# A change to a kernel

A Trainium2 kernel in raw Bass. Each change is traced through the code before it is run; then its result is given, and at the end why.

## The inputs

From the reference program:

~~~python
D_MODEL = 1024
BATCH = 1
SEQ = 128
DEPTH = 4
DEC_BATCH = 1
DEC_SEQ = 128
PAST_LEN = 128
GRID_W = 64
N_MIXERS = 3
N_DN = (DEPTH + 2) // 3
N_SC = (DEPTH + 1) // 3
N_NA = DEPTH // 3
N_DENSE = (DEPTH + 1) // 2
N_MOE = DEPTH // 2
DN_DK = 128
DN_DV = 128
DN_HEADS = D_MODEL // DN_DK
DN_CONV = 3
DN_CHUNK = 64
SC_CONV = 3
NA_HD = 64
NA_HEADS = D_MODEL // NA_HD
WIN_H = 8
WIN_W = 16
NA_QB = WIN_W
NA_KB = 2 * WIN_W
D_FF = 2816
N_EXPERTS = 8
TOP_K = 2
D_FF_EXPERT = 1408
EPS = 1e-6
NEG_INF = -1e30
kernel_name = "hybrid_diffusion_trunk_step"
~~~

## The kernel

This version passes the check below. Parts that the changes do not touch are left out, as marked.

~~~python
from contextlib import ExitStack
import numpy as np
import concourse.bass as bass
from concourse import mybir
ALU = mybir.AluOpType
ACT = mybir.ActivationFunctionType
AX = mybir.AxisListType
F32 = mybir.dt.float32
P = 128
DM = 1024
KC = DM // P
T = 128
# ... lines 13 to 17 left out
DFF, DFE, NE, TOP_K = 2816, 1408, 8, 2
# ... lines 19 to 22 left out
SLOTS = 11
SLOT = 3072
SCR = 3
LEV = 6
HB = 64
# ... lines 28 to 34 stand in the diff
C_CAP = C_RK + NE * NE
NCONST = C_CAP + 2 * P
def shape_constants():
    c = np.zeros((P, NCONST), np.float32)
# ... lines 39 to 79 left out
class Plan:
    def __init__(self):
        self.first, self.slot, self.before, self.arrived = [], [], [], []
        self.scratch, self.scratch_before, self.moe_slot, self.moe_before = {}, {}, {}, {}
        self.ada = {}
        holder, landed, ptr, held, k = [None] * SLOTS, [0] * SLOTS, 0, [], 0
        def add(n, dmas):
# ... lines 87 to 122 left out
PLAN = Plan()
DN_LAYERS = [l for l in range(DEPTH) if KIND[l] == "dn"]
def trunk(nc, a, outs):
    y_p, y_s, new_dn, new_k, new_v = outs
    with ExitStack() as ctx:
# ... lines 128 to 134 left out
        cst = sb("cst", [P, NCONST])
# ... lines 136 to 140 left out
        tick = sb("tick", [P, 1])
        work = sb("work", [P, 10240])
        wab = sb("wab", [P, KC, 32])
        rout = sb("rout", [P, KC, NE])
# ... lines 145 to 151 stand in the diff
        tri = [cst[:, C_TF:C_TF + P], cst[:, C_TB:C_TB + P]]
        blk64 = cst[:, C_BLK:C_BLK + P]
        identc = cst[:, C_IDC:C_IDC + HB]
        def level(l):
            v = cst[:, C_LEV + 2 * l * HB:C_LEV + (2 * l + 2) * HB].rearrange("p (d n) -> p d n", d=2)
            return v[:, :, None, :].to_broadcast([P, 2, 2, HB])
        def wk(off, *dims):
            n = int(np.prod(dims))
            assert off + n <= 10240
            v = work[:, off:off + n]
            if len(dims) == 1:
                return v
            names = "abcd"[:len(dims)]
            return v.rearrange("p (%s) -> p %s" % (" ".join(names), " ".join(names)),
                               **dict(zip(names, dims)))
# ... lines 167 to 176 left out
        W1, W2, W3, W4 = 2048, 4096, 6144, 8192
        xtok = wk(0, 2, DM)
        prow = wk(2048, 9, P)
        gate_s = wk(W1, 3, NT)
# ... lines 181 to 203 stand in the diff
        qT, kT, zT = wk(W1, KC, NT), wk(W2, KC, NT), wk(W3, KC, NT)
        vtok = wk(W4, H, 2, P)
        ktok = hT[:, 0:4, :].rearrange("p a b -> p (a b)").rearrange("p (h n) -> p h n", h=H)
        na_bias = wk(W3, NH, P)
# ... lines 208 to 215 left out
        kv_out, y_out = sem("kv_out"), sem("y_out")
        unit_done = sem("unit_done")
        p_pro, p_ss, p_gu, p_ab, p_at = (sem("p_" + n) for n in ("pro", "ss", "gu", "ab", "at"))
# ... lines 219 to 223 left out
        d_chain, d_pro, d_x, d_h, d_prod, d_act, d_mix, d_conv, d_l2, d_vt, d_kt, d_ct = (
# ... lines 225 to 227 left out
        d_dec, d_qd, d_m, d_r0, d_v = (sem("d_" + n) for n in ("dec", "qd", "m", "r0", "v"))
        d_loc, d_max, d_p, d_pt = (sem("d_" + n) for n in ("loc", "max", "p", "pt"))
        a_chain, a_pro, a_sq, a_rs, a_h, a_pj, a_sl, a_silu, a_l2sq, a_l2n, a_l2r, a_gate = (
            sem("a_" + n) for n in ("chain", "pro", "sq", "rs", "h", "pj", "sl", "silu", "l2sq", "l2n", "l2r", "gate"))
        a_dec, a_qe, a_ut, a_y, a_z, a_o = (sem("a_" + n) for n in ("dec", "qe", "ut", "y", "z", "o"))
        a_cp, a_exp, a_pt, a_mix = (sem("a_" + n) for n in ("cp", "exp", "pt", "mix"))
# ... lines 234 to 242 stand in the diff
        SL0 = {0: 0, 3: 12}
        L20 = {0: 0, 2: 12, 3: 20}
        VT0, KT0 = {0: 0, 2: 4, 3: 8}, {0: 0, 2: 2, 3: 4}
# ... lines 246 to 251 left out
        GATE, UP, GATE_D, UP_D = [0, 4, 6], [1, 5, 7], 2, 3
        PG, PU = [0, 2, 0], [1, 3, 1]
# ... lines 254 to 258 left out
        def spread(pairs, x, n):
            at = n * pairs + x
# ... lines 261 to 263 left out
        def sv(i, *dims):
            n = int(np.prod(dims))
            v = sm[:, i, 0:n]
            if len(dims) == 1:
                return v
            names = "abcd"[:len(dims)]
            return v.rearrange("p (%s) -> p %s" % (" ".join(names), " ".join(names)),
                               **dict(zip(names, dims)))
        DTB, EXPA, U_, BCP, MAX0, AU, EX, LN1, EB, G_, B1, BETA, GC, TG, EG, KD, NEG_EG, BKD = range(18)
        LG, CMB, MX4, GQ, SEL, MX = range(18, 24)
# ... lines 274 to 284 left out
        def ROWS512(l, core=False):
# ... lines 286 to 300 left out
        def _(sp):
# ... lines 302 to 304 left out
            done = [0]
# ... lines 306 to 324 left out
            def panel(n, w, n0, width):
                slot_free(n)
                dst = ring[:, PLAN.slot[n], 0:KC * width].rearrange("p (k n) -> p k n", k=KC)
# ... lines 328 to 341 left out
            for l in range(DEPTH):
# ... lines 343 to 381 left out
                if l % 2 == 0:
# ... lines 383 to 385 left out
                    with sp.Fori(1, DFF // DFE) as it:
                        for j in range(SLOTS):
                            sp.wait_ge(unit_done, it * SLOTS + (n0 + j - SLOTS + 1))
                            dense(it, j)
                else:
                    for j in range(SLOTS):
                        if PLAN.moe_before[l][j]:
# ... lines 393 to 399 stand in the diff
                            if j in GU_FREE:
                                sp.wait_ge(moe["p_gu"], (done[0] + r) * 6 + GU_FREE[j])
                            else:
                                sp.wait_ge(moe["p_dn"], (done[0] + r) * 4 + DN_FREE[j])
# ... lines 404 to 411 left out
        def _(po):
# ... lines 413 to 433 left out
            def dn_states(l):
# ... lines 435 to 440 left out
                for h in range(H):
                    po.wait_ge(a_o, H * i + h + 1)
                    po.dma_start(new_dn[0, j, :, h].rearrange("d k v -> k d v"), STG(l, h % 2)) \
# ... lines 444 to 468 stand in the diff
                po.dma_start(rpb_sb[3 * h:3 * h + 3, 48:79], a["na_rpb"][0, h, WIN_H - 2:WIN_H + 1, :]) \
                    .then_inc(rpb_in, 16)
            po.wait_ge(rpb_in, 16 * NH)
            po.dma_start(rpad.rearrange("r (c u) -> r c u", u=127),
                         rpb_sb[0:48, None, :].to_broadcast([48, GRID_W, 127])).then_inc(rpb_rows, 16)
# ... lines 474 to 502 left out
        def _(pe):
            def mm(out, lhsT, rhs, start=True, stop=True, **kw):
                return pe.matmul(out, lhsT, rhs, start=start, stop=stop, **kw)
# ... lines 506 to 537 left out
            def norm(s):
                for k in range(KC):
                    if k % 2 == 0:
# ... lines 541 to 546 stand in the diff
                for c in range(2):
                    for k in range(KC):
                        if s is not None and c == 0:
                            pe.wait_ge(d_h, 8 * s + k + 1)
                            pe.wait_ge(a_h, 8 * s + k + 1)
# ... lines 552 to 565 left out
            def deltanet(l):
# ... lines 567 to 645 left out
                    def f(h, p, hd, X, Y, Z):
                        pe.wait_ge(a_ut, nth(hd, lev - 1, LEV))
                        for c, r in blocks():
                            ins = mm(ps[r, X, HB * c:HB * c + HB], AT(l, p)[r, c, r], UT(l, p)[r, 0, c, :])
                        ins.then_inc(p_w, 1)
                    return f
                def s_ut(lev):
                    def f(h, p, hd, X, Y, Z):
                        pe.wait_ge(d_m, nth(hd, lev - 1, LEV - 1))
                        last = lev == LEV - 1
                        if not last:
                            for c, r in blocks():
                                mm(utps(Y, 0, c, r), UT(l, p)[r, 1, c, :], MW(l, p)[r, c, :], False, False,
                                   skip_group_check=True)
                        for c, r in blocks():
                            ins = mm(utps(Y, 1, c, r), MW(l, p)[r, c, :], UT(l, p)[r, 1, c, :], False, last,
                                     skip_group_check=True)
                        ins.then_inc(p_ut, 1)
# ... lines 664 to 711 left out
            def shortconv(l):
                u = PLAN.first[l]["in"]
                for n in range(12):
                    j, part = n // 3, n % 3
# ... lines 716 to 798 left out
                        scores(j + 1)
                    values(j)
                pe.wait_ge(a_mix, KC)
# ... lines 802 to 814 stand in the diff
                        g, k = m // 2, 4 * (m % 2) + c
                        ins = pe.transpose(ps[:, 4 + m, c * P:(c + 1) * P], hT[:, k, g * P:(g + 1) * P], ident)
# ... lines 817 to 834 stand in the diff
                    return ring[:, PLAN.moe_slot[l][j], 0:KC * width].rearrange("p (k n) -> p k n", k=KC)
                def down_rows(c):
                    j, at = (GATE_D + c, KC * DW) if c < 2 else (8 + (c - 2) // 3, (c - 2) % 3 * DM)
                    return ring[:, PLAN.moe_slot[l][j], at:at + DM]
                def landed(q, j):
                    pe.wait_ge(moe_in[j], q * (32 if j in (GATE_D, UP_D) else 16)
                               + (32 if j in (GATE_D, UP_D) else 16))
# ... lines 842 to 869 left out
                def down(q, s, first):
# ... lines 871 to 877 left out
                    for c in range(3 * s, min(3 * s + 3, 11)):
                        w = down_rows(c)
                        for b in range(STEPS):
                            x = P * (c % 3) + BLK * b if s < 3 else P * (c - 9) + CAP
                            lhsT = ma_T[:, s if s < 3 else b, x:x + BLK]
                            for g in range(4):
                                ins = mm(ps[BLK * g:BLK * (g + 1), 4 + b // 2, QUARTER * (b % 2):QUARTER * (b % 2 + 1)],
# ... lines 885 to 890 stand in the diff
                    turn(q, 0)
                    down(q, 0, first)
                    gate_up(q, 2, first)
                    turn(q, 1)
                    down(q, 1, first)
                    pe.wait_ge(moe["d_g"], q + (i + 2))
                    gather(0)
                    gather(1)
                    turn(q, 2)
                    down(q, 2, first)
                    down(q, 3, first)
                pe.wait_ge(moe["a_ht"], 2 * i + 2)
                pe.wait_ge(moe["d_ht"], 2 * i + 2)
                pe.wait_ge(moe["d_g"], q0 + (i + 1))
# ... lines 905 to 915 stand in the diff
                    pe.wait_ge(moe["d_yt"], 2 * i + g + 1)
                    for k in range(KC):
                        ins = pe.transpose(ps[:, 2 * g + k // 4, (k % 4) * P:(k % 4 + 1) * P],
                                           y_tok[:, g, k * P:(k + 1) * P], ident)
# ... lines 920 to 979 left out
        def _(act):
            chained = [0]
            def link(ins):
                chained[0] += 1
                ins.then_inc(a_chain, 1)
                act.wait_ge(a_chain, chained[0])
            def f(out, in_, fn, **kw):
                return act.activation(out, in_, fn, **kw)
# ... lines 988 to 1026 left out
            def deltanet(l):
# ... lines 1028 to 1063 left out
                def s_ut(lev):
                    def g(h, p, hd, X, Y):
                        act.wait_ge(p_ut, nth(hd, lev, LEV))
                        first = 256 if lev == LEV - 1 else 0
                        last = 256 if lev == 0 else 512
# ... lines 1069 to 1137 left out
            done = [0]
            def experts(l):
                i, q0 = l // 2, done[0]
                act.wait_ge(moe["d_lg"], i + 1)
                f(sv(CMB, 16), sv(CMB, 16), ACT.Exp).then_inc(moe["a_lg"], 1)
                for m in range(0, 4, 2):
                    act.wait_ge(moe["p_ht"], 4 * i + m + 1)
# ... lines 1145 to 1151 stand in the diff
                        act.wait_ge(moe["d_act"], q * 3 + s)
                    f(mg_s[0:CAP, DW:GW], ps[0:CAP, PG[s], DW:GW], ACT.Silu)
                    f(mg_s[:, 0:DW], ps[:, PG[s], 0:DW], ACT.Silu).then_inc(moe["a_silu"], 1)
                def turned(q, s, first):
                    act.wait_ge(moe["p_tr"], q * 3 + (s + 1))
                    if not first:
                        act.wait_ge(moe["p_dn"], q * 4)
                    f(ma_T[:, s, 0:2 * P + CAP], ps[:, 6, 0:2 * P + CAP], ACT.Copy).then_inc(moe["a_at"], 1)
# ... lines 1160 to 1171 stand in the diff
                    q = q0 + r
                    if not first:
                        output(q - 1)
                    gated(q, 0, first)
                    if not first:
                        store(q - 1, r - 1)
                    gated(q, 1, first)
                    turned(q, 0, first)
                    gated(q, 2, first)
# ... lines 1181 to 1200 stand in the diff
                    act.wait_ge(p_gu, it * SLOTS + (c0 + j + 1))
                    if not first or j >= 3:
                        act.wait_ge(d_act, it * SLOTS + (c0 + j - last_in(j) + 1))
                    f(gate_s[:, j % 3, :], ps[:, FB[j % 3], 0:NT], ACT.Silu).then_inc(a_silu, 1)
# ... lines 1205 to 1215 left out
        def _(dve):
            chained = [0]
            def link(ins):
                chained[0] += 1
                ins.then_inc(d_chain, 1)
                dve.wait_ge(d_chain, chained[0])
            tt, ts, stt, cp = dve.tensor_tensor, dve.tensor_scalar, dve.scalar_tensor_tensor, dve.tensor_copy
# ... lines 1223 to 1294 left out
            def deltanet(l):
# ... lines 1296 to 1348 left out
                def col(k, d, g, h):
                    n = (2 * d + g) * H + h
                    return sv(k, 32)[:, n:n + 1]
# ... lines 1352 to 1385 left out
                    def f(h, p, hd, X, Y, Z):
                        dve.wait_ge(p_w, nth(hd, lev - 1, LEV - 1))
                        tt(four(MW(l, p)), ps[:, X, 0:4 * HB].rearrange("p (d g n) -> p d g n", d=2, g=2), level(lev),
                           ALU.mult).then_inc(d_m, 1)
# ... lines 1390 to 1395 left out
                done = 0
                for h0 in range(0, H, 2):
                    for x, step in enumerate(steps):
                        for p in range(2):
                            step(h0 + p, p, H * i + h0 + p, 2 + 2 * p, 3 + 2 * p, 6 + p)
                        if l == 0:
# ... lines 1402 to 1407 left out
                            done = now
# ... lines 1409 to 1438 left out
            def attention(l):
# ... lines 1440 to 1463 left out
                def local(j):
# ... lines 1465 to 1471 left out
                    mx = sv(MX4, 32)[:, 8 * p:8 * p + 4]
# ... lines 1473 to 1486 left out
                for j in range(KC):
                    if j + 1 < KC:
                        local(j + 1)
                    weigh(j)
                    dve.wait_ge(p_pt, j + 1)
                    cp(PT(j % 2)[:, 1, :], ps[:, 5, 0:384]).then_inc(d_pt, 1)
# ... lines 1493 to 1499 stand in the diff
                other = lg[:, :, None, :].to_broadcast(shape)
                own = lg[:, :, :, None].to_broadcast(shape)
                tt(rk[:, 0], other, own, ALU.is_gt)
                link(tt(rk[:, 1], other, own, ALU.is_equal))
                lower = cst[:, C_RK:C_RK + 64].rearrange("p (e f) -> p e f", e=NE)
# ... lines 1505 to 1508 left out
                sel, mx = sv(SEL, 16), sv(MX, 4)
                dve.tensor_reduce(sel, rk[:, 0].rearrange("p g e f -> p (g e) f"), AX.X, ALU.add)
                link(dve.tensor_reduce(mx[:, 0:2], lg, AX.X, ALU.max))
                ts(sel, sel, float(TOP_K), None, ALU.is_lt).then_inc(moe["d_sel"], 1)
                dve.wait_ge(moe["d_sel"], i + 1)
                tt(e, lg, mx[:, 0:2, None].to_broadcast([P, 2, NE]), ALU.subtract).then_inc(moe["d_lg"], 1)
                dve.wait_ge(moe["a_lg"], i + 1)
# ... lines 1516 to 1578 stand in the diff
                dve.tensor_reduce(hi_lo[:, :, 0], col_v, AX.X, ALU.max)
                dve.tensor_reduce(hi_lo[:, :, 1], col_v, AX.X, ALU.add)
                link(dve.tensor_reduce(w_hi_lo[:, :, 1], col_w, AX.X, ALU.add))
# ... lines 1582 to 1586 left out
                ts(rows_at, hi_lo, -1.0, None, ALU.add).then_inc(moe["d_idx"], 1)
            def experts(l):
                i, q0 = l // 2, done[0]
# ... lines 1590 to 1608 stand in the diff
                    if not first:
                        dve.wait_ge(moe["p_tr"], q * 3 + (s - 2))
                    tt(ma_s[0:CAP, s, DW:GW], mg_s[0:CAP, DW:GW], ps[0:CAP, PU[s], DW:GW], ALU.mult)
                    tt(ma_s[:, s, 0:DW], mg_s[:, 0:DW], ps[:, PU[s], 0:DW], ALU.mult).then_inc(moe["d_act"], 1)
                def body(r, first):
                    q = q0 + r
                    if not first:
# ... lines 1616 to 1638 stand in the diff
                    for b in range(4):
                        dve.wait_ge(moe["p_yt"], 4 * i + 2 * g + b // 2 + 1)
                        for k in (2 * b, 2 * b + 1):
# ... lines 1642 to 1692 left out
~~~

## The check

Each version is built for the chip and then run in the instruction-level simulator with its race detector on. The run must end, and the outputs must be finite and agree with the reference within bounds. A version can fail by a data race, a semaphore race, a deadlock, NaN or inf, wrong values, a read of memory that it has not written, or a refusal by the build. The simulator fills memory that was never written with NaN and refuses most reads of bytes that still belong to an earlier tile.

## Change 1, to the kernel above

~~~diff
--- before.py
+++ after.py
@@ -28,7 +28,10 @@
 CAP, BLK, GW, DW = 96, 32, 384, 256
 STEPS, QUARTER = 3, 256
 EXTRA = 5
+NARROW = NE - 1
 COLS = NE + EXTRA + 1
+RND = NE + EXTRA
+CAND = 3 * NE
 KIND = ["dn", "sc", "na", "dn"]
 C_ID, C_ONE, C_TF, C_TB, C_BLK, C_NAM, C_IDC, C_LEV = 0, 128, 256, 384, 512, 640, 768, 832
 C_RK = C_LEV + LEV * 2 * HB
@@ -145,7 +148,7 @@
         arow = sb("arow", [P, 32])
         sm = sb("sm", [P, 24, 32])
         ps = ctx.enter_context(nc.psum_tensor("ps", [P, 8, 512], F32))
-        y_rows = nc.dram_tensor("y_rows", ((NE + EXTRA) * CAP, DM), F32, kind="Internal").ap()
+        y_rows = nc.dram_tensor("y_rows", (RND * P, DM), F32, kind="Internal").ap()
         rpad = nc.dram_tensor("rpb_rows", (NH * 3, GRID_W * 127), F32, kind="Internal").ap()
         ident = cst[:, C_ID:C_ID + P]
         ones = cst[:, C_ONE:C_ONE + P]
@@ -181,23 +184,26 @@
         act_s = wk(W1 + 768, 3, NT)
         rstd = wk(W1 + 1536, NT)
         h_tok = wk(0, 2, DM)
-        xg = wk(2048, KC, CAP)
-        ma_s, ma_T, mg_s = wk(2816, STEPS, GW), wk(3968, STEPS, GW), wk(5120, GW)
-        y_e = wk(5504, STEPS, QUARTER)
-        G_sel = wk(6272, 2, CAP)
-        y_hi, y_lo, y_tok = wk(0, 2, DM), wk(2048, 2, DM), wk(4096, 2, DM)
-        iota = wk(7680, P)
-        rk = wk(6464, 2, 2, NE * NE).rearrange("p a b (e f) -> p a b e f", e=NE)
-        slotv, combv, cand = wk(7808, 2, COLS), wk(7836, 2, COLS), wk(7864, 2, 2 * NE)
-        over = wk(7896, 2 * NE)
-        place, before_e = wk(7912, 2 * NE), wk(6720, 2, NE * NE).rearrange("p a (e f) -> p a e f", e=NE)
-        pick, picked = wk(7928, EXTRA, 2 * NE), wk(6848, 2, EXTRA * 2 * NE)
-        col_v, col_w = wk(8008, 2, COLS), wk(8036, 2, COLS)
-        hi_lo, w_hi_lo = wk(8064, 2, 2), wk(8068, 2, 2)
-        experts_f = wk(8072, COLS)
-        rows_at = wk(8086, 2, 2).bitcast(mybir.dt.uint32)
-        order_e = wk(8090, COLS).bitcast(mybir.dt.int32)
-        rounds = wk(8132, 1).bitcast(mybir.dt.int32)
+        xg = wk(2048, KC, P)
+        ma_s, ma_T, mg_s = wk(3072, STEPS, GW), wk(4480, STEPS, GW), wk(5888, GW)
+        ma_sd, ma_Td = wk(4224, DW), wk(5632, DW)
+        y_e, y_w = wk(6272, STEPS, QUARTER), wk(6272, DM)
+        G_sel = wk(7296, 2, P)
+        y_lo, y_hi, y_tok = wk(7552, 2, DM), wk(0, 2, DM), wk(2048, 2, DM)
+        pick, picked = wk(7552, RND, CAND), wk(7864, 2, RND * CAND)
+        rk = wk(8488, 2, 2, NE * NE).rearrange("p a b (e f) -> p a b e f", e=NE)
+        before_e = wk(8744, 2, NE * NE).rearrange("p a (e f) -> p a e f", e=NE)
+        raw, cand, where, taken = wk(8872, 2, NE), wk(8888, 2, CAND), wk(8936, CAND), wk(8960, CAND)
+        count, top_e, cap_e, is_top = wk(8984, NE), wk(8992, 1), wk(8993, NE), wk(9001, NE)
+        comb_c = wk(9009, 2, CAND)
+        iota = wk(9600, P)
+        slotv, combv = wk(9728, 2, COLS), wk(9756, 2, COLS)
+        col_v, col_w = wk(9784, 2, COLS), wk(9812, 2, COLS)
+        hi_lo, w_hi_lo = wk(9840, 2, 2), wk(9844, 2, 2)
+        experts_f, cap_r = wk(9848, COLS), wk(9862, COLS)
+        rows_at = wk(9876, 2, 2).bitcast(mybir.dt.uint32)
+        order_e = wk(9880, COLS).bitcast(mybir.dt.int32)
+        rounds = wk(9894, 1).bitcast(mybir.dt.int32)
         sc_b, sc_c = wk(W1, 2, 2, NT), wk(W1 + 1024, 2, 2, NT)
         sc_cu = wk(W2, 2, 2, 2, 130)
         sc_y = wk(W3, 2, 2, NT)
@@ -234,9 +240,10 @@
         o_z, filled = sem("o_z"), sem("filled")
         moe_in = [sem(f"moe_in{x}") for x in range(SLOTS)]
         moe = {n: sem(f"m_{n}") for n in
-             ("p_gu", "p_tr", "p_dn", "p_ga", "p_ht", "p_rt", "p_yt",
-              "a_silu", "a_at", "a_y", "a_xg", "a_ht", "a_lg", "a_hi",
-              "d_act", "d_y", "d_g", "d_xg", "d_ht", "d_sel", "d_np", "d_lg", "d_idx", "d_yt", "y_out", "o_all", "y_in0", "y_in1")}
+             ("p_gu", "p_tr", "p_dn", "p_ga", "p_ht", "p_rt", "p_yt", "p_gd", "p_td",
+              "a_silu", "a_at", "a_y", "a_xg", "a_ht", "a_lg", "a_lo", "a_sd", "a_td",
+              "d_act", "d_y", "d_g", "d_xg", "d_ht", "d_sel", "d_np", "d_lg", "d_idx", "d_yt", "d_ad", "y_out", "o_all", "o_but",
+              "lo_in", "hi_in0", "hi_in1")}
         ctx.enter_context(nc.allow_non_contiguous_dma("weight panels and small parameters"))
         PE_STEPS, AT_STEP = 16, [0, 1, 3, 5, 7, 9, 11, 14]
         PJ0 = {0: 0, 1: 16, 2: 24, 3: 36}
@@ -393,7 +400,8 @@
                             free(*PLAN.moe_before[l][j])
                         expert(0, j)
                     sp.wait_ge(moe["d_np"], l // 2 + 1)
-                    n_more = sp.value_load(rounds[0:1, 0:1], min_val=NE - 1, max_val=NE - 1 + EXTRA)
+                    n_last = sp.value_load(rounds[0:1, 0:1], min_val=1, max_val=1 + EXTRA)
+                    n_more = sp.snap(n_last + (NARROW - 1))
                     with sp.Fori(0, n_more) as r:
                         e = sp.value_load(order_e[0:1, bass.ds(r + 1, 1)], min_val=0, max_val=NE - 1)
                         for j in (0, 1, 4, 5, 2, 3, 6, 7, 8, 9, 10):
@@ -444,25 +452,29 @@
                         .then_inc(state_out[h % 2], 16)
             dn_small(0)
             po.memset(tick[0:1, :], 0.0).then_inc(moe["y_out"], 64)
-            for x in range(4):
-                po.dma_start(y_rows[NE * CAP + 120 * x:NE * CAP + 120 * (x + 1), :], a["x_prompt"][0, 0:120, :]) \
-                    .then_inc(filled, 16)
+            for x in range(EXTRA):
+                po.dma_start(y_rows[P * (NE + x):P * (NE + x + 1), :], a["x_prompt"][0]).then_inc(filled, 16)
             done = [0]
             def experts(l):
                 i, q0 = l // 2, done[0]
                 po.wait_ge(moe["d_np"], i + 1)
-                n_more = po.value_load(rounds[0:1, 0:1], min_val=NE - 1, max_val=NE - 1 + EXTRA)
-                done[0] = po.snap(q0 + n_more + 1)
+                n_last = po.value_load(rounds[0:1, 0:1], min_val=1, max_val=1 + EXTRA)
+                done[0] = po.snap(q0 + n_last + NARROW)
+                def fetch(dst, x, landed):
+                    for g in range(2):
+                        po.indirect_dma_start(dst[:, g, :], None, y_rows,
+                                              bass.IndirectOffsetOnAxis(ap=rows_at[:, g, x:x + 1], axis=0)) \
+                            .then_inc(landed[g], 16)
+                po.wait_ge(moe["y_out"], done[0] * 64)
+                po.tensor_tensor(tick[0:1, :], iota[0:1, 0:1], iota[0:1, 0:1], ALU.mult).then_inc(moe["o_but"], 1)
+                po.wait_ge(moe["d_idx"], i + 1)
+                po.wait_ge(moe["o_but"], i + 1)
+                po.wait_ge(filled, 16 * EXTRA)
+                fetch(y_lo, 1, [moe["lo_in"]] * 2)
                 po.wait_ge(moe["y_out"], done[0] * 64 + 64)
                 po.tensor_tensor(tick[0:1, :], iota[0:1, 0:1], iota[0:1, 0:1], ALU.mult).then_inc(moe["o_all"], 1)
-                po.wait_ge(moe["d_idx"], i + 1)
                 po.wait_ge(moe["o_all"], i + 1)
-                po.wait_ge(filled, 64)
-                for g in range(2):
-                    for dst, x in ((y_hi, 0), (y_lo, 1)):
-                        po.indirect_dma_start(dst[:, g, :], None, y_rows,
-                                              bass.IndirectOffsetOnAxis(ap=rows_at[:, g, x:x + 1], axis=0)) \
-                            .then_inc(moe[f"y_in{g}"], 16)
+                fetch(y_hi, 0, [moe["hi_in0"], moe["hi_in1"]])
             po.memset(rpb_sb[0:48, :], 0.0).then_inc(o_z, 1)
             po.wait_ge(o_z, 1)
             for h in range(NH):
@@ -541,6 +553,8 @@
                         pe.wait_ge(a_sq, 4 * s + k // 2 + 1)
                     ins = mm(ps[:, 7, 0:NT], ones, hT[:, k, :], k == 0, k == KC - 1)
                 ins.then_inc(p_ss, 1)
+                for _ in range(6):
+                    mm(ps[:, 6, 0:2 * P], ident, cst[:, C_TF:C_TF + 2 * P])
             def project(n, b, rhs, s=None):
                 arrive(n)
                 w = ring[:, PLAN.slot[n], 0:KC * 256].rearrange("p (k n) -> p k n", k=KC)
@@ -802,13 +816,14 @@
             done = [0]
             def experts(l):
                 s, i, q0 = 2 * l + 1, l // 2, done[0]
-                pe.wait_ge(d_h, 8 * s + 8)
-                pe.wait_ge(a_h, 8 * s + 8)
+                mm(ps[:, 3, P:2 * P], ones, tri[0])
                 pe.wait_ge(small_in, SMALL[l] + (16 if l == 3 else 0))
-                for g in range(2):
-                    for k in range(KC):
+                for k in range(KC):
+                    pe.wait_ge(d_h, 8 * s + k + 1)
+                    pe.wait_ge(a_h, 8 * s + k + 1)
+                    for g in range(2):
                         ins = mm(ps[:, 2, 8 * g:8 * g + 8], hT[:, k, g * P:(g + 1) * P], rout[:, k, :],
-                                 k == 0, k == KC - 1)
+                                 k == 0 and g == 0, k == KC - 1, skip_group_check=True)
                 ins.then_inc(moe["p_rt"], 1)
                 for m in range(4):
                     for c in range(4):
@@ -817,18 +832,15 @@
                     ins.then_inc(moe["p_ht"], 1)
                 pe.wait_ge(moe["d_sel"], i + 1)
                 sel = sv(SEL, 2, NE)
-                mm(ps[:, 3, 0:8], tri[0], sel[:, 0, :])
-                mm(ps[:, 3, 8:16], tri[0], sel[:, 1, :], True, False)
-                mm(ps[:, 3, 8:16], ones, sel[:, 0, :], False, True)
-                mm(ps[:, 3, 16:24], ones, sel[:, 0, :], True, False)
-                mm(ps[:, 3, 16:24], ones, sel[:, 1, :], False, True)
-                mm(ps[:, 3, P:2 * P], ones, tri[0]).then_inc(moe["p_rt"], 1)
-                pe.wait_ge(moe["d_np"], i + 1)
+                mm(ps[:, 3, 0:16], tri[0], sv(SEL, 16), True, False, skip_group_check=True)
+                mm(ps[:, 3, 8:16], ones, sel[:, 0, :], False, True, skip_group_check=True).then_inc(moe["p_rt"], 1)
+                mm(ps[:, 6, 16:24], ones, sel[:, 0, :], True, False)
+                mm(ps[:, 6, 16:24], ones, sel[:, 1, :], False, True).then_inc(moe["p_rt"], 1)
                 def gather(half):
                     for c in range(4):
                         k = 4 * half + c
                         for g in range(2):
-                            ins = mm(ps[:, 7 - 5 * half, c * CAP:(c + 1) * CAP], h_tok[:, g, k * P:(k + 1) * P],
+                            ins = mm(ps[:, 7 - 5 * half, c * P:(c + 1) * P], h_tok[:, g, k * P:(k + 1) * P],
                                      G_sel[:, g, :], g == 0, g == 1)
                     ins.then_inc(moe["p_ga"], 1)
                 def weights(j, width):
@@ -885,6 +897,68 @@
                                          lhsT, w[:, QUARTER * g:QUARTER * (g + 1)], c == 0 and b % 2 == 0, c == 10,
                                          skip_group_check=True)
                     ins.then_inc(moe["p_dn"], 1)
+                def whole(q, j, bank, at, width):
+                    landed(q, j)
+                    w = weights(j, width)
+                    for k in range(KC):
+                        ins = mm(ps[:, bank, at:at + width], xg[:, k, :], w[:, k, :], k == 0, k == KC - 1)
+                    return ins
+                def gate_up_wide(q, s):
+                    if s == 0:
+                        pe.wait_ge(moe["a_xg"], q + (i + 1))
+                        pe.wait_ge(moe["d_xg"], q + (i + 1))
+                    if s == 2:
+                        pe.wait_ge(moe["d_act"], q * 3 + 1)
+                    whole(q, GATE[s], PG[s], 0, GW).then_inc(moe["p_gu"], 1)
+                    whole(q, UP[s], PU[s], 0, GW).then_inc(moe["p_gu"], 1)
+                def turn_wide(q, s):
+                    pe.wait_ge(moe["d_act"], q * 3 + (s + 1))
+                    if s > 0:
+                        pe.wait_ge(moe["a_at"], q * 3 + s)
+                    if s == 2:
+                        pe.wait_ge(moe["a_td"], q - (7 * i + 6))
+                    for c in range(3):
+                        ins = pe.transpose(ps[:, 6, c * P:(c + 1) * P], ma_s[:, s, c * P:(c + 1) * P], ident)
+                    ins.then_inc(moe["p_tr"], 1)
+                def turn_last(q):
+                    pe.wait_ge(moe["d_ad"], q - (7 * i + 6))
+                    pe.wait_ge(moe["a_at"], q * 3 + 2)
+                    for c in range(2):
+                        ins = pe.transpose(ps[:, 6, c * P:(c + 1) * P], ma_sd[:, c * P:(c + 1) * P], ident)
+                    ins.then_inc(moe["p_td"], 1)
+                def down_wide(q, s):
+                    if s < 3:
+                        pe.wait_ge(moe["a_at"], q * 3 + (s + 1))
+                    else:
+                        pe.wait_ge(moe["a_td"], q - (7 * i + 6))
+                    if s == 0:
+                        pe.wait_ge(moe["a_y"], q)
+                        pe.wait_ge(moe["d_y"], q)
+                    for j in {0: (8,), 1: (9,), 2: (10,), 3: ()}[s]:
+                        landed(q, j)
+                    for c in range(3 * s, min(3 * s + 3, 11)):
+                        w = down_rows(c)
+                        lhsT = ma_T[:, s, P * (c % 3):P * (c % 3 + 1)] if s < 3 else ma_Td[:, P * (c - 9):P * (c - 8)]
+                        for x in range(2):
+                            ins = mm(ps[:, 4 + x, :], lhsT, w[:, 512 * x:512 * x + 512], c == 0, c == 10)
+                    ins.then_inc(moe["p_dn"], 1)
+                def wide(q):
+                    gate_up_wide(q, 0)
+                    gate_up_wide(q, 1)
+                    turn_wide(q, 0)
+                    down_wide(q, 0)
+                    whole(q, GATE_D, 7, 0, DW)
+                    whole(q, UP_D, 7, DW, DW).then_inc(moe["p_gd"], 1)
+                    gate_up_wide(q, 2)
+                    turn_wide(q, 1)
+                    down_wide(q, 1)
+                    turn_last(q)
+                    pe.wait_ge(moe["d_g"], q + (i + 2))
+                    gather(0)
+                    gather(1)
+                    turn_wide(q, 2)
+                    down_wide(q, 2)
+                    down_wide(q, 3)
                 def body(q, first):
                     gate_up(q, 0, first)
                     gate_up(q, 1, first)
@@ -905,11 +979,13 @@
                 gather(0)
                 gather(1)
                 body(q0, True)
+                with pe.Fori(1, NARROW) as r:
+                    body(q0 + r, False)
                 pe.wait_ge(moe["d_np"], i + 1)
-                n_more = pe.value_load(rounds[0:1, 0:1], min_val=NE - 1, max_val=NE - 1 + EXTRA)
-                with pe.Fori(0, n_more) as r:
-                    body(q0 + 1 + r, False)
-                done[0] = pe.snap(q0 + n_more + 1)
+                n_last = pe.value_load(rounds[0:1, 0:1], min_val=1, max_val=1 + EXTRA)
+                with pe.Fori(0, n_last) as r:
+                    wide(q0 + NARROW + r)
+                done[0] = pe.snap(q0 + n_last + NARROW)
                 pe.wait_ge(moe["a_xg"], done[0] + (i + 1))
                 pe.wait_ge(moe["d_xg"], done[0] + (i + 1))
                 for g in range(2):
@@ -1145,7 +1221,7 @@
                     f(h_tok[:, m // 2, 0:512], ps[:, 4 + m, :], ACT.Copy).then_inc(moe["a_ht"], 1)
                 def tokens(q):
                     act.wait_ge(moe["p_ga"], q * 2 + (2 * i + 1))
-                    f(xg[:, 0:4, :].rearrange("p k n -> p (k n)"), ps[:, 7, 0:4 * CAP], ACT.Copy).then_inc(moe["a_xg"], 1)
+                    f(xg[:, 0:4, :].rearrange("p k n -> p (k n)"), ps[:, 7, :], ACT.Copy).then_inc(moe["a_xg"], 1)
                 def gated(q, s, first):
                     act.wait_ge(moe["p_gu"], q * 6 + (2 * s + 1))
                     if not first or s > 0:
@@ -1160,12 +1236,12 @@
                 def output(q):
                     act.wait_ge(moe["p_dn"], q * 4 + 4)
                     act.wait_ge(moe["y_out"], q * 64 + 64)
-                    f(y_e[:, 0:2, :].rearrange("p b n -> p (b n)"), ps[:, 4, :], ACT.Copy).then_inc(moe["a_y"], 1)
+                    f(y_w[:, 0:512], ps[:, 4, :], ACT.Copy).then_inc(moe["a_y"], 1)
                 def store(q, r):
                     act.wait_ge(moe["a_y"], q + 1)
                     act.wait_ge(moe["d_y"], q + 1)
                     for x in range(4):
-                        act.dma_start(y_rows[bass.ds(r * CAP, CAP), QUARTER * x:QUARTER * (x + 1)]
+                        act.dma_start(y_rows[bass.ds(r * P, CAP), QUARTER * x:QUARTER * (x + 1)]
                                       .rearrange("(b t) n -> t b n", b=STEPS), y_e[BLK * x:BLK * (x + 1)]) \
                             .then_inc(moe["y_out"], 16)
                 def body(r, first):
@@ -1181,20 +1257,58 @@
                     turned(q, 1, first)
                     tokens(q + 1)
                     turned(q, 2, first)
+                def store_wide(q, r):
+                    act.wait_ge(moe["a_y"], q + 1)
+                    act.wait_ge(moe["d_y"], q + 1)
+                    for x in range(4):
+                        act.dma_start(y_rows[bass.ds(r * P + BLK * x, BLK), :], y_w[BLK * x:BLK * (x + 1), :]) \
+                            .then_inc(moe["y_out"], 16)
+                def gated_wide(q, s):
+                    act.wait_ge(moe["p_gu"], q * 6 + (2 * s + 1))
+                    if s == 2:
+                        act.wait_ge(moe["d_ad"], q - (7 * i + 6))
+                    else:
+                        act.wait_ge(moe["d_act"], q * 3 + s)
+                    f(mg_s, ps[:, PG[s], 0:GW], ACT.Silu).then_inc(moe["a_silu"], 1)
+                def turned_wide(q, s):
+                    act.wait_ge(moe["p_tr"], q * 3 + (s + 1))
+                    act.wait_ge(moe["p_dn"], q * 4)
+                    f(ma_T[:, s, :], ps[:, 6, 0:GW], ACT.Copy).then_inc(moe["a_at"], 1)
+                def wide(r, after_narrow):
+                    q = q0 + r
+                    output(q - 1)
+                    gated_wide(q, 0)
+                    (store if after_narrow else store_wide)(q - 1, r - 1)
+                    gated_wide(q, 1)
+                    turned_wide(q, 0)
+                    act.wait_ge(moe["p_gd"], q - (7 * i + 6))
+                    act.wait_ge(moe["d_act"], q * 3 + 2)
+                    f(mg_s[:, 0:DW], ps[:, 7, 0:DW], ACT.Silu).then_inc(moe["a_sd"], 1)
+                    gated_wide(q, 2)
+                    turned_wide(q, 1)
+                    act.wait_ge(moe["p_td"], q - (7 * i + 6))
+                    act.wait_ge(moe["p_dn"], q * 4)
+                    f(ma_Td, ps[:, 6, 0:DW], ACT.Copy).then_inc(moe["a_td"], 1)
+                    tokens(q + 1)
+                    turned_wide(q, 2)
                 tokens(q0)
                 body(0, True)
+                with act.Fori(1, NARROW) as r:
+                    body(r, False)
+                wide(NARROW, True)
                 act.wait_ge(moe["d_np"], i + 1)
-                n_more = act.value_load(rounds[0:1, 0:1], min_val=NE - 1, max_val=NE - 1 + EXTRA)
-                with act.Fori(0, n_more) as r:
-                    body(r + 1, False)
-                last = act.snap(q0 + n_more)
+                n_last = act.value_load(rounds[0:1, 0:1], min_val=1, max_val=1 + EXTRA)
+                with act.Fori(1, n_last) as r:
+                    wide(r + NARROW, False)
+                last = act.snap(q0 + n_last + (NARROW - 1))
                 done[0] = act.snap(last + 1)
                 output(last)
-                store(last, n_more)
+                store_wide(last, n_last + (NARROW - 1))
                 act.wait_ge(moe["d_idx"], i + 1)
+                act.wait_ge(moe["lo_in"], 32 * (i + 1))
                 for g in range(2):
-                    act.wait_ge(moe[f"y_in{g}"], 32 * (i + 1))
-                    f(y_hi[:, g, :], y_hi[:, g, :], ACT.Copy, scale=w_hi_lo[:, g, 0:1]).then_inc(moe["a_hi"], 1)
+                    ins = f(y_lo[:, g, :], y_lo[:, g, :], ACT.Copy, scale=w_hi_lo[:, g, 1:2])
+                ins.then_inc(moe["a_lo"], 1)
             def ffn(l):
                 c0 = FFN0[l]
                 def unit(it, j, first):
@@ -1493,7 +1607,7 @@
             done = [0]
             def routing(l):
                 i = l // 2
-                dve.wait_ge(moe["p_rt"], 2 * i + 1)
+                dve.wait_ge(moe["p_rt"], 3 * i + 1)
                 lg, e = sv(LG, 2, NE), sv(CMB, 2, NE)
                 link(cp(sv(LG, 16), ps[:, 2, 0:16]))
                 shape = [P, 2, NE, NE]
@@ -1516,63 +1630,83 @@
                 link(tt(sv(CMB, 16), sv(CMB, 16), sel, ALU.mult))
                 link(dve.tensor_reduce(mx[:, 2:4], e, AX.X, ALU.add))
                 link(dve.reciprocal(mx[:, 2:4], mx[:, 2:4]))
-                dve.memset(slotv[:, :, NE:COLS], -1.0)
-                link(dve.memset(combv[:, :, NE:COLS], 0.0))
-                tt(combv[:, :, 0:NE], e, mx[:, 2:4, None].to_broadcast([P, 2, NE]), ALU.mult)
-                dve.wait_ge(moe["p_rt"], 2 * i + 2)
-                link(tt(slotv[:, :, 0:NE], ps[:, 3, 0:16].rearrange("p (g e) -> p g e", g=2),
-                        sv(SEL, 2, NE), ALU.mult))
-                link(ts(slotv[:, :, 0:NE], slotv[:, :, 0:NE], -1.0, None, ALU.add))
-                link(ts(iota, ps[:, 3, P:2 * P], -1.0, None, ALU.add))
+                ts(iota, ps[:, 3, P:2 * P], -1.0, None, ALU.add)
+                dve.memset(slotv[:, :, RND:COLS], -1.0)
+                dve.memset(combv[:, :, RND:COLS], 0.0)
+                for x in range(3):
+                    ins = tt(comb_c[:, :, NE * x:NE * (x + 1)], e, mx[:, 2:4, None].to_broadcast([P, 2, NE]), ALU.mult)
+                dve.wait_ge(moe["p_rt"], 3 * i + 2)
+                link(tt(raw, ps[:, 3, 0:16].rearrange("p (g e) -> p g e", g=2), sv(SEL, 2, NE), ALU.mult))
+                link(ts(raw, raw, -1.0, None, ALU.add))
+                for g in range(2):
+                    ins = ts(G_sel[:, g, :], iota, raw[:, g, 0:1], None, ALU.is_equal)
+                ins.then_inc(moe["d_g"], 1)
                 for m in range(1, 4, 2):
                     dve.wait_ge(moe["p_ht"], 4 * i + m + 1)
                     cp(h_tok[:, m // 2, 512:1024], ps[:, 4 + m, :]).then_inc(moe["d_ht"], 1)
             def overflow(l):
                 i = l // 2
-                both = [P, 2, NE]
+                dve.wait_ge(moe["p_rt"], 3 * i + 3)
+                link(cp(count, ps[:, 6, 16:24]))
+                es = iota[:, 0:NE]
+                link(stt(taken[:, 0:NE], count, float(NE), es, ALU.mult, ALU.subtract))
+                link(dve.tensor_reduce(top_e, taken[:, 1:NE], AX.X, ALU.max))
+                link(ts(is_top, taken[:, 0:NE], top_e, None, ALU.is_equal))
+                link(dve.memset(is_top[:, 0:1], 0.0))
+                link(tt(cap_e, is_top, es, ALU.mult))
+                link(dve.tensor_reduce(top_e, cap_e, AX.X, ALU.add))
+                link(ts(cap_e, es, top_e, None, ALU.is_gt))
+                link(tt(where[:, 0:NE], es, cap_e, ALU.subtract))
+                link(ts(cap_e, where[:, 0:NE], -1.0, float(NARROW), ALU.mult, ALU.add))
+                link(tt(cap_e, cap_e, is_top, ALU.mult))
+                link(tt(where[:, 0:NE], where[:, 0:NE], cap_e, ALU.add))
+                link(ts(cap_e, is_top, float(P - CAP), float(CAP), ALU.mult, ALU.add))
+                link(tt(count, count, cap_e, ALU.subtract))
+                dve.memset(taken[:, 0:NE], 1.0)
                 for x in range(2):
-                    ts(over[:, NE * x:NE * (x + 1)], ps[:, 3, 16:24], float(CAP * (x + 1)) + 0.5, None, ALU.is_gt)
-                    ins = ts(cand[:, :, NE * x:NE * (x + 1)], slotv[:, :, 0:NE], float(1 - CAP * (x + 1)), None, ALU.add)
-                link(ins)
+                    ts(taken[:, NE * (x + 1):NE * (x + 2)], count, float(P * x) + 0.5, None, ALU.is_gt)
+                ts(cand[:, :, 0:NE], raw, 1.0, None, ALU.add)
+                link(tt(cand[:, :, NE:2 * NE], raw, cap_e[:, None, :].to_broadcast([P, 2, NE]), ALU.subtract))
+                ts(cand[:, :, 2 * NE:CAND], cand[:, :, NE:2 * NE], float(1 - P), None, ALU.add)
+                link(ts(cand[:, :, NE:2 * NE], cand[:, :, NE:2 * NE], 1.0, None, ALU.add))
                 lower = cst[:, C_RK:C_RK + 64].rearrange("p (e f) -> p e f", e=NE)
                 for x in range(2):
-                    ins = tt(before_e[:, x], over[:, None, NE * x:NE * (x + 1)].to_broadcast([P, NE, NE]), lower, ALU.mult)
+                    ins = tt(before_e[:, x], taken[:, None, NE * (x + 1):NE * (x + 2)].to_broadcast([P, NE, NE]), lower,
+                             ALU.mult)
                 link(ins)
                 mx = sv(MX, 4)
-                dve.tensor_reduce(place, before_e.rearrange("p a e f -> p (a e) f"), AX.X, ALU.add)
-                dve.tensor_reduce(mx[:, 0:1], over[:, 0:NE], AX.X, ALU.add)
-                link(dve.tensor_reduce(mx[:, 1:2], over, AX.X, ALU.add))
-                link(ts(place[:, NE:2 * NE], place[:, NE:2 * NE], mx[:, 0:1], None, ALU.add))
-                shape = [P, EXTRA, 2 * NE]
-                link(tt(pick, place[:, None, :].to_broadcast(shape), iota[:, 0:EXTRA, None].to_broadcast(shape),
+                dve.tensor_reduce(where[:, NE:CAND], before_e.rearrange("p a e f -> p (a e) f"), AX.X, ALU.add)
+                dve.tensor_reduce(mx[:, 0:1], taken[:, NE:2 * NE], AX.X, ALU.add)
+                link(dve.tensor_reduce(mx[:, 1:2], taken[:, NE:CAND], AX.X, ALU.add))
+                link(ts(where[:, 2 * NE:CAND], where[:, 2 * NE:CAND], mx[:, 0:1], None, ALU.add))
+                link(ts(where[:, NE:CAND], where[:, NE:CAND], float(NE), None, ALU.add))
+                shape = [P, RND, CAND]
+                link(tt(pick, where[:, None, :].to_broadcast(shape), iota[:, 0:RND, None].to_broadcast(shape),
                         ALU.is_equal))
-                link(tt(pick, pick, over[:, None, :].to_broadcast(shape), ALU.mult))
-                four = [P, EXTRA, 2, NE]
-                by_e = pick.rearrange("p x (a e) -> p x a e", a=2)
-                part = picked.rearrange("p g (x c) -> p g x c", x=EXTRA)
+                link(tt(pick, pick, taken[:, None, :].to_broadcast(shape), ALU.mult))
+                part = picked.rearrange("p g (x c) -> p g x c", x=RND)
+                of_e = [P, RND, 3, NE]
+                link(tt(part[:, 0].rearrange("p x (a e) -> p x a e", a=3), pick.rearrange("p x (a e) -> p x a e", a=3),
+                        iota[:, None, None, 0:NE].to_broadcast(of_e), ALU.mult))
+                link(dve.tensor_reduce(experts_f[:, 0:RND], part[:, 0], AX.X, ALU.add))
+                cp(order_e[:, 0:RND], experts_f[:, 0:RND])
+                ts(rounds, mx[:, 1:2], 1.0, None, ALU.add).then_inc(moe["d_np"], 1)
                 for g in range(2):
                     ins = tt(part[:, g], pick, cand[:, g, None, :].to_broadcast(shape), ALU.mult)
                 link(ins)
-                dve.tensor_reduce(slotv[:, :, NE:NE + EXTRA], part, AX.X, ALU.add).then_inc(d_chain, 1)
-                chained[0] += 1
-                dve.wait_ge(d_chain, chained[0])
-                link(ts(slotv[:, :, NE:NE + EXTRA], slotv[:, :, NE:NE + EXTRA], -1.0, None, ALU.add))
+                link(dve.tensor_reduce(slotv[:, :, 0:RND], part, AX.X, ALU.add))
+                link(ts(slotv[:, :, 0:RND], slotv[:, :, 0:RND], -1.0, None, ALU.add))
                 for g in range(2):
-                    ins = tt(part[:, g].rearrange("p x (a e) -> p x a e", a=2), by_e,
-                             combv[:, g, None, None, 0:NE].to_broadcast(four), ALU.mult)
+                    ins = tt(part[:, g], pick, comb_c[:, g, None, :].to_broadcast(shape), ALU.mult)
                 link(ins)
-                link(dve.tensor_reduce(combv[:, :, NE:NE + EXTRA], part, AX.X, ALU.add))
-                cp(experts_f[:, 0:NE], iota[:, 0:NE])
-                link(tt(part[:, 0].rearrange("p x (a e) -> p x a e", a=2), by_e,
-                        iota[:, None, None, 0:NE].to_broadcast(four), ALU.mult))
-                link(dve.tensor_reduce(experts_f[:, NE:NE + EXTRA], part[:, 0], AX.X, ALU.add))
-                cp(order_e[:, 0:NE + EXTRA], experts_f[:, 0:NE + EXTRA])
-                ts(rounds, mx[:, 1:2], float(NE - 1), None, ALU.add).then_inc(moe["d_np"], 1)
+                link(dve.tensor_reduce(combv[:, :, 0:RND], part, AX.X, ALU.add))
             def chosen_rows(l):
-                ts(col_v, slotv, -0.5, None, ALU.is_gt)
-                link(ts(col_w, slotv, float(CAP) - 0.5, None, ALU.is_lt))
+                ts(cap_r, iota[:, 0:COLS], float(NARROW), float(P - CAP), ALU.is_ge, ALU.mult)
+                link(ts(col_v, slotv, -0.5, None, ALU.is_gt))
+                link(ts(cap_r, cap_r, float(CAP), None, ALU.add))
+                link(tt(col_w, slotv, cap_r[:, None, :].to_broadcast([P, 2, COLS]), ALU.is_lt))
                 link(tt(col_w, col_w, col_v, ALU.mult))
-                link(ts(experts_f, iota[:, 0:COLS], float(CAP), 1.0, ALU.mult, ALU.add))
+                link(ts(experts_f, iota[:, 0:COLS], float(P), 1.0, ALU.mult, ALU.add))
                 link(tt(col_v, slotv, experts_f[:, None, :].to_broadcast([P, 2, COLS]), ALU.add))
                 link(tt(col_v, col_v, col_w, ALU.mult))
                 link(tt(col_w, col_w, combv, ALU.mult))
@@ -1590,19 +1724,39 @@
                 routing(l)
                 def col(t, g, q):
                     return t[:, g, q:q + 1] if isinstance(q, int) else t[:, g, bass.ds(q, 1)]
-                def chosen(q, r, first):
-                    if not first:
-                        dve.wait_ge(moe["p_ga"], q * 2 + 2 * i)
+                def chosen(q, r):
+                    dve.wait_ge(moe["p_ga"], q * 2 + 2 * i)
                     for g in range(2):
-                        ins = ts(G_sel[:, g, :], iota[:, 0:CAP], col(slotv, g, r), None, ALU.is_equal)
+                        ins = ts(G_sel[:, g, :], iota, col(slotv, g, r), None, ALU.is_equal)
                     ins.then_inc(moe["d_g"], 1)
                 def tokens(q):
                     dve.wait_ge(moe["p_ga"], q * 2 + (2 * i + 2))
-                    cp(xg[:, 4:8, :].rearrange("p k n -> p (k n)"), ps[:, 2, 0:4 * CAP]).then_inc(moe["d_xg"], 1)
+                    cp(xg[:, 4:8, :].rearrange("p k n -> p (k n)"), ps[:, 2, :]).then_inc(moe["d_xg"], 1)
                 def output(q):
                     dve.wait_ge(moe["p_dn"], q * 4 + 4)
                     dve.wait_ge(moe["y_out"], q * 64 + 64)
                     cp(y_e[:, 2, :], ps[:, 5, 0:QUARTER]).then_inc(moe["d_y"], 1)
+                def output_wide(q):
+                    dve.wait_ge(moe["p_dn"], q * 4 + 4)
+                    dve.wait_ge(moe["y_out"], q * 64 + 64)
+                    cp(y_w[:, 512:1024], ps[:, 5, :]).then_inc(moe["d_y"], 1)
+                def gated_wide(q, s):
+                    dve.wait_ge(moe["a_silu"], q * 3 + (s + 1))
+                    dve.wait_ge(moe["p_gu"], q * 6 + (2 * s + 2))
+                    dve.wait_ge(moe["p_tr"], q * 3 + (s - 2))
+                    tt(ma_s[:, s, :], mg_s, ps[:, PU[s], 0:GW], ALU.mult).then_inc(moe["d_act"], 1)
+                def wide(r, after_narrow):
+                    q = q0 + r
+                    (output if after_narrow else output_wide)(q - 1)
+                    gated_wide(q, 0)
+                    gated_wide(q, 1)
+                    dve.wait_ge(moe["a_sd"], q - (7 * i + 6))
+                    if not after_narrow:
+                        dve.wait_ge(moe["p_td"], q - (7 * i + 7))
+                    tt(ma_sd, mg_s[:, 0:DW], ps[:, 7, DW:2 * DW], ALU.mult).then_inc(moe["d_ad"], 1)
+                    chosen(q + 1, r + 1)
+                    gated_wide(q, 2)
+                    tokens(q + 1)
                 def gated(q, s, first):
                     dve.wait_ge(moe["a_silu"], q * 3 + (s + 1))
                     dve.wait_ge(moe["p_gu"], q * 6 + (2 * s + 2))
@@ -1616,23 +1770,26 @@
                         output(q - 1)
                     gated(q, 0, first)
                     gated(q, 1, first)
-                    chosen(q + 1, r + 1, False)
+                    chosen(q + 1, r + 1)
                     gated(q, 2, first)
                     tokens(q + 1)
-                chosen(q0, 0, True)
                 overflow(l)
                 tokens(q0)
                 chosen_rows(l)
-                n_more = dve.value_load(rounds[0:1, 0:1], min_val=NE - 1, max_val=NE - 1 + EXTRA)
                 body(0, True)
-                with dve.Fori(0, n_more) as r:
-                    body(r + 1, False)
-                last = dve.snap(q0 + n_more)
+                with dve.Fori(1, NARROW) as r:
+                    body(r, False)
+                wide(NARROW, True)
+                n_last = dve.value_load(rounds[0:1, 0:1], min_val=1, max_val=1 + EXTRA)
+                with dve.Fori(1, n_last) as r:
+                    wide(r + NARROW, False)
+                last = dve.snap(q0 + n_last + (NARROW - 1))
                 done[0] = dve.snap(last + 1)
-                output(last)
+                output_wide(last)
+                dve.wait_ge(moe["a_lo"], i + 1)
                 for g in range(2):
-                    dve.wait_ge(moe["a_hi"], 2 * i + g + 1)
-                    stt(y_tok[:, g, :], y_lo[:, g, :], w_hi_lo[:, g, 1:2], y_hi[:, g, :], ALU.mult, ALU.add) \
+                    dve.wait_ge(moe[f"hi_in{g}"], 16 * (i + 1))
+                    stt(y_tok[:, g, :], y_hi[:, g, :], w_hi_lo[:, g, 0:1], y_lo[:, g, :], ALU.mult, ALU.add) \
                         .then_inc(moe["d_yt"], 1)
                 for g in range(2):
                     t = slice(g * P, (g + 1) * P)
~~~

### Trace

1. The hunks in order.
   - Constants: NARROW=7, RND=13, CAND=24.
   - `y_rows` becomes 13*128 rows.
   - The `work` map is redrawn, with new `ma_sd`, `ma_Td`, `y_w`, `cap_r`, `comb_c`.
   - Semaphores p_gd, p_td, a_lo, a_sd, a_td, d_ad, o_but, lo_in, hi_in0 and hi_in1 are added.
   - SP: `n_more` comes from `n_last`.
   - Pool: the fill and a split fetch.
   - PE norm: six extra matmuls into bank 6, columns 0:256.
   - PE experts: iota matmul moved early (bank 3), router loop reordered (bank 2), rank sums in bank 3, counts in bank 6 columns 16:24, then the wide body.
   - ACT: wide copies, stores, `y_lo` scaling.
   - DVE: routing, overflow, chosen_rows, wide body, final combine.

2. `work` offsets.
   - xg 2048..3072, ma_s ..4224, ma_sd ..4480, ma_T ..5632, ma_Td ..5888, mg_s ..6272, y_w ..7296, G_sel ..7552.
   - pick is 13*24=312, to 7864. picked is 624, to 8488. rk to 8744, before_e to 8872, raw to 8888, cand to 8936, where to 8960, taken to 8984, count to 8992, comb_c to 9057.
   - iota 9600..9728, slotv to 9754, combv 9756..9782, rounds at 9894. All are below 10240.
   - `y_lo` covers 7552..9600, over routing scratch only. Its fetch waits `d_idx`, whose increment stands after the scratch is used. `iota` and everything above it survive.
   - `y_hi` covers h_tok (0..2048). Its fetch waits for all y_out, which follows every gather. Closed.

3. Counts on the loops.
   - SP: n_more = n_last+6, so with n_last=1 there are 7 further rounds, 8 in all. PE: body q0, Fori 1..6, then wide once, 8 in all.
   - done = q0+n_last+7 = q0+8. ACT and DVE: body, six bodies, wide(7), then Fori(1,n_last), also 8.
   - With n_last=6 there are 13 rounds, which matches RND.
   - For l=1, i=0, q=7: `q-(7*i+6)`=1, so the first a_td, d_ad and p_gd wait for 1. If layer 1 ran 8 rounds, then for i=1 q0=8, first wide q=15, 15-13=2, the second increment. If it ran 13 rounds, q=20, 20-13=7, after six earlier increments. Closed.

4. Does any wide wait form a cycle?
   - PE q: gate_up 0 and 1, then turn 0 needs d_act 3q+1. DVE supplies this from a_silu and p_gu.
   - DW gate and up in bank 7 give p_gd. ACT waits p_gd and d_act 3q+2, which came from gated_wide 1, so a_sd follows, then d_ad.
   - ACT gated 2 waits d_ad and p_gu, and PE gate_up 2 waits d_act 3q+1. turn_last needs d_ad and a_at 3q+2, from ACT turned 1, whose p_tr 3q+2 PE has already issued.
   - d_g for q+1 comes from chosen after d_ad. turn 2 then waits d_act 3q+3 and a_td. No cycle appears.
   - Bank 7 then receives gather(0); its readers have finished by d_ad. Closed.

5. Does the `d_g` count still hold? Routing now increments it once in place of `chosen(q0, 0, True)`, and PE waits q0+i+1 before the first gather. For i=0 that is 1. G_sel for round 0 compares iota with `raw[:, g, 0:1]`. Expert 0 is never picked as top, because `is_top[:, 0:1]` is zeroed, so place 0 remains expert 0. Closed.

6. Iota and rank sums in bank 3.
   - `mm(ps[:, 3, P:2 * P], ones, tri[0])` precedes the router matmuls on PE, and p_rt 3i+1 follows, so the DVE read after that wait is covered: PE matmuls complete in program order.
   - `mm(ps[:, 3, 0:16], tri[0], sv(SEL,16), True, ...)` begins after d_sel, while DVE may still be reading iota in bank 3. The iota `ts` stands after the two exchanges with ACT and the reciprocal, and nothing orders PE's rank matmuls after it. The bytes differ (0:16 against 128:256) but the bank is one. The Trainium skill's PSUM page says a TensorE write and a VectorE read of one bank and quadrant collide even at disjoint columns. Whether the timing overlaps depends on the schedule.

7. Counts in bank 6. Who else uses that bank at this time?
   - PE writes the token transposes: `pe.transpose(ps[:, 4 + m, c * P:(c + 1) * P], ...)` for m=0..3, banks 4, 5, 6, 7. m=2 fills all 512 columns of bank 6 and raises p_ht to 4i+3.
   - The reader is ACT: for m in (0, 2), wait p_ht 4i+m+1, then `f(h_tok[:, m // 2, 0:512], ps[:, 4 + m, :], ACT.Copy)`. For m=2 this reads bank 6, columns 0:512, into h_tok group 1.
   - After the transposes PE waits only `d_sel >= i+1`, then issues the bank 3 sums, then `mm(ps[:, 6, 16:24], ones, sel[:, 0, :], True, False)` and its partner.

8. Does d_sel imply that ACT has copied bank 6?
   - On ACT the copies stand after `act.wait_ge(moe["d_lg"], i + 1)` and the Exp. On DVE, d_lg is incremented by the subtract that follows `dve.wait_ge(moe["d_sel"], i + 1)`.
   - With i=0: DVE raises d_sel to 1, PE is released, DVE only then raises d_lg to 1, ACT runs Exp over 16 columns, copies bank 4, then bank 6. The bank 6 copy therefore starts after d_sel, never before it.

9. Does another wait order it? PE's `pe.wait_ge(moe["a_ht"], 2 * i + 2)` would cover the copy, but it stands after the definitions, just before the first `gather(0)`, later than the count matmuls. Between the last p_ht increment and the count matmuls the diff prints every line, and the only wait is d_sel. ACT's wait on p_ht 4i+3 is met by the transposes, not by the count matmul. PE's write of columns 16:24 and ACT's read of the same columns are unordered.

10. Effect if the write lands first: h_tok group 1, columns 16..23, would hold selection counts in place of activations, and expert inputs would be wrong. In the old version the counts went to bank 3, columns 16:24, apart from bank 6. The other direction is closed: DVE's read of counts waits p_rt 3i+3, and the first turn into bank 6 waits d_act, after overflow on DVE.

11. Remaining places. The norm warmups write bank 6 after a_sq waits; its earlier readers lie partly in omitted lines. The early `y_lo` fetch waits all stores but the last; the lo row belongs to the earlier round of a token's two, so it is never in the last round. `y_rows` fill blocks are 128 rows from P*NE and are awaited by `16 * EXTRA`.

12. Weighing. The bank 6 conflict stands on every schedule of layer 1, at identical bytes, with no semaphore between the two accesses. The bank 3 overlap is a lesser case of the same kind. Wrong values would be a consequence seen later than the race report. The forecast is a data race between the PE count matmul and the ACT copy of h_tok.

Verdict before the run: it fails with a data race (chance of passing: 4 in 100).

### Result

The version failed with a data race.

~~~text
PsumBankConflict: PSUM bank conflict (core 0): Activation READ(ps) and the earlier PE WRITE(ps) both use PSUM bank 6, partitions 0-31, and nothing orders them: the earlier instruction is PE instruction #2898 and engine Activation is only synchronized with PE instructions through #2890.
Prior Instruction I-4497 :  PE Matmult out=[dt.float32@ps_set+3088:[[4096, 128], [1, 8]]] in=[dt.float32@sm_set+712:[[768, 128], [1, 8]], dt.float32@cst_set+128:[[1920, 128], [1, 128]]] start_tensor_calc=False stop_tensor_calc=True tile_size=(128, 128) tile_position=(0, 0)  update:S[m_p_rt]++1
Current Instruction I-10454 : ACT Activation wait:S[m_p_ht]>=3 out=[dt.float32@work_set+1024:[[10240, 128], [1, 512]]] in=[dt.float32@ps_set+3072:[[4096, 128], [1, 512]], 0, 1, 0] func=ActivationFunctionType.Copy  update:S[m_a_ht]++1
~~~

## Trying a fix

Steps 7 to 9 found it: PE #2898 is the second count matmul, while ACT's copy of bank 6 waits only `m_p_ht>=3`, reached at #2890. The counts need `a_ht` at 2i+2. Step 6's bank 3 overlap needs the iota read after `p_rt` 3i+2.

~~~diff
--- before.py
+++ after.py
@@ -835,4 +835,5 @@
                 mm(ps[:, 3, 0:16], tri[0], sv(SEL, 16), True, False, skip_group_check=True)
                 mm(ps[:, 3, 8:16], ones, sel[:, 0, :], False, True, skip_group_check=True).then_inc(moe["p_rt"], 1)
+                pe.wait_ge(moe["a_ht"], 2 * i + 2)
                 mm(ps[:, 6, 16:24], ones, sel[:, 0, :], True, False)
                 mm(ps[:, 6, 16:24], ones, sel[:, 1, :], False, True).then_inc(moe["p_rt"], 1)
@@ -1631,5 +1632,4 @@
                 link(dve.tensor_reduce(mx[:, 2:4], e, AX.X, ALU.add))
                 link(dve.reciprocal(mx[:, 2:4], mx[:, 2:4]))
-                ts(iota, ps[:, 3, P:2 * P], -1.0, None, ALU.add)
                 dve.memset(slotv[:, :, RND:COLS], -1.0)
                 dve.memset(combv[:, :, RND:COLS], 0.0)
@@ -1637,4 +1637,5 @@
                     ins = tt(comb_c[:, :, NE * x:NE * (x + 1)], e, mx[:, 2:4, None].to_broadcast([P, 2, NE]), ALU.mult)
                 dve.wait_ge(moe["p_rt"], 3 * i + 2)
+                ts(iota, ps[:, 3, P:2 * P], -1.0, None, ALU.add)
                 link(tt(raw, ps[:, 3, 0:16].rearrange("p (g e) -> p g e", g=2), sv(SEL, 2, NE), ALU.mult))
                 link(ts(raw, raw, -1.0, None, ALU.add))
~~~

ACT's two copies depend on `d_lg` and `p_ht`, neither of which needs the count matmul, so the new PE wait closes no cycle. The iota read now follows both rank matmuls, and `d_ht` holds back the next write to bank 3. The main remaining risk is hidden later: the early `y_lo` fetch beside the last store to `y_rows`, which a detector could judge by whole tensor. Chance of passing: 77 in 100.

The patched version deadlocked.

~~~text
DeadlockException: Deadlock detected!
simulate(): machine quiescent with 41 timeline(s) still parked — deadlock:
  core 0 I-1032: parked on SemWait { wait: SyncWait { sync_type: semaphore, id: 236, ant_name: Some("m_y_out"), wait_mode: sem_ge_reg, wait_value: None, wait_reg: Some("Pool_tmp_1029") }, receive_overhead_ns: 35 }
  core 0 I-1035: parked on DeviceAcquire { device: Engine { engine: Pool, component: WAIT_STAGE }, role: OTHER, parts: DeviceParts { mask: 65535, mode: 0 } }
  core 0 I-10640: parked on SemWait { wait: SyncWait { sync_type: semaphore, id: 207, ant_name: Some("m_p_gu"), wait_mode: sem_ge_reg, wait_value: None, wait_reg: Some("Activation_tmp_10636") }, receive_overhead_ns: 4 }
[cut]
~~~

### A second try, on top of the first

The bank conflict no longer shows; a second fault does. The list is cut, but by instruction distance I-10640 is likely the first `p_gu` wait of ACT's `Fori(1, n_last)` loop. Every earlier runtime-count loop had at least seven trips; this one, and DVE's, has none when `n_last` is 1. If `Fori` enters its body without a test, ACT runs `wide(8)`: `output(7)` passes, then `p_gu` 49 never comes because PE and SP stop after eight rounds. The last store is never issued, so Pool stays parked on `m_y_out`. Printed counts for longer runs balance, which favours this reading. A repair needs loops of `n_last` trips, always at least one: the narrow output and store go ahead of the loop, and each wide round ends with its own.

~~~diff
--- before.py
+++ after.py
@@ -1276,9 +1276,7 @@
                     act.wait_ge(moe["p_dn"], q * 4)
                     f(ma_T[:, s, :], ps[:, 6, 0:GW], ACT.Copy).then_inc(moe["a_at"], 1)
-                def wide(r, after_narrow):
+                def wide(r):
                     q = q0 + r
-                    output(q - 1)
                     gated_wide(q, 0)
-                    (store if after_narrow else store_wide)(q - 1, r - 1)
                     gated_wide(q, 1)
                     turned_wide(q, 0)
@@ -1293,17 +1291,18 @@
                     tokens(q + 1)
                     turned_wide(q, 2)
+                    output(q)
+                    store_wide(q, r)
                 tokens(q0)
                 body(0, True)
                 with act.Fori(1, NARROW) as r:
                     body(r, False)
-                wide(NARROW, True)
+                output(q0 + (NARROW - 1))
+                store(q0 + (NARROW - 1), NARROW - 1)
                 act.wait_ge(moe["d_np"], i + 1)
                 n_last = act.value_load(rounds[0:1, 0:1], min_val=1, max_val=1 + EXTRA)
-                with act.Fori(1, n_last) as r:
-                    wide(r + NARROW, False)
+                with act.Fori(0, n_last) as r:
+                    wide(r + NARROW)
                 last = act.snap(q0 + n_last + (NARROW - 1))
                 done[0] = act.snap(last + 1)
-                output(last)
-                store_wide(last, n_last + (NARROW - 1))
                 act.wait_ge(moe["d_idx"], i + 1)
                 act.wait_ge(moe["lo_in"], 32 * (i + 1))
@@ -1747,16 +1746,15 @@
                     dve.wait_ge(moe["p_tr"], q * 3 + (s - 2))
                     tt(ma_s[:, s, :], mg_s, ps[:, PU[s], 0:GW], ALU.mult).then_inc(moe["d_act"], 1)
-                def wide(r, after_narrow):
+                def wide(r):
                     q = q0 + r
-                    (output if after_narrow else output_wide)(q - 1)
                     gated_wide(q, 0)
                     gated_wide(q, 1)
                     dve.wait_ge(moe["a_sd"], q - (7 * i + 6))
-                    if not after_narrow:
-                        dve.wait_ge(moe["p_td"], q - (7 * i + 7))
+                    dve.wait_ge(moe["p_td"], q - (7 * i + 7))
                     tt(ma_sd, mg_s[:, 0:DW], ps[:, 7, DW:2 * DW], ALU.mult).then_inc(moe["d_ad"], 1)
                     chosen(q + 1, r + 1)
                     gated_wide(q, 2)
                     tokens(q + 1)
+                    output_wide(q)
                 def gated(q, s, first):
                     dve.wait_ge(moe["a_silu"], q * 3 + (s + 1))
@@ -1781,11 +1779,10 @@
                 with dve.Fori(1, NARROW) as r:
                     body(r, False)
-                wide(NARROW, True)
+                output(q0 + (NARROW - 1))
                 n_last = dve.value_load(rounds[0:1, 0:1], min_val=1, max_val=1 + EXTRA)
-                with dve.Fori(1, n_last) as r:
-                    wide(r + NARROW, False)
+                with dve.Fori(0, n_last) as r:
+                    wide(r + NARROW)
                 last = dve.snap(q0 + n_last + (NARROW - 1))
                 done[0] = dve.snap(last + 1)
-                output_wide(last)
                 dve.wait_ge(moe["a_lo"], i + 1)
                 for g in range(2):
~~~

ACT, DVE and PE now each run `n_last` wide rounds, never zero. Outputs keep their order and counts; only the previous round's store moves ahead of the first gate, and it needs DVE's output alone. The first `p_td` wait asks for 0 in layer 1 and an already reached count in layer 3. The zero-trip reading is an inference, and the `y_lo` fetch beside the last store remains untested. Chance of passing: 73 in 100.

The patched version passed the check.

The passing run bears out the zero-trip reading; whether `n_last` was 1 was not printed. The bank 3 move was never tested alone, and nothing was run on a chip. The patch cures both faults. It gives up the counts' overlap with ACT's `h_tok` copies, and in wide rounds the first gate's place ahead of the previous store. "it needs DVE's output alone" is false: `store` waits `a_y` too.

## Why change 1 failed

The rule is in the Trainium skill's PSUM page: a TensorE write and a ScalarE or VectorE read of one bank and quadrant need an order, even at disjoint columns. Before the change the counts shared bank 3 with the rank sums and iota, and DVE read all of these after `p_rt` 2i+2; until the first gather, PE wrote nothing to bank 6 after the transposes that ACT copies.

The second fault has its own rule: a counted loop whose body runs before any test needs at least one trip. The runs agree with that reading of `Fori`. Before the change the printed count was at least `NE - 1`, that is 7. Peeling one wide round on ACT and DVE left `Fori(1, n_last)`, which has no trip to make when `n_last` is 1, while PE and SP peel no wide round from their counts. The extra round then waits for matmuls that PE never issues.

A chip could be harmed by the first fault: for accesses that overlap in time the page reports `PSUM_COLLISION` with wrong read data, and eight columns can be overwritten before the copy. Not run on a chip.

The trace in hindsight. The forecast was right. Steps 7 to 9 decided it, and the first result confirms them.

Step 2 is false in two numbers: "slotv to 9754" and "combv 9756..9782". COLS is 14, so each takes 28 columns: slotv ends at 9756, combv at 9784. The layout still does not overlap.

Step 3 is false for `n_last` of 1 in "then Fori(1,n_last), also 8": with a loop that enters its body untested, ACT and DVE start a ninth round. The semaphore counts checked there balance only if all engines run the same number of rounds. This second fault stayed hidden until the bank 6 conflict was gone.

Step 6 is false in "two exchanges with ACT": the printed code has one, `d_lg` answered by `a_lg`; `d_sel` is waited for by PE and by DVE itself. Its conclusion stands, since PE waits for nothing that follows the iota read. No run's message names that pair. The patched version reads iota after the wait for `p_rt` 3i+2.

Step 11 left the norm warmups open on omitted lines, and its claim about the lo row rests on left-out lines of `chosen_rows`. The patched version passed with both unchanged.

To carry over. When an access moves to another PSUM bank, list every other engine's accesses to the same quadrants of that bank and check that a chain of waits orders each pair. Where the write falls on bytes still to be read, it must come after that read; a semaphore raised before the reader is even released, such as `d_sel` here, does not give that order. When a round is peeled off a runtime-count loop, check the smallest count: the loop that remains may have no trip left to make.
